# A change to a kernel

A Trainium2 kernel in raw Bass. Each change is traced through the code before it is run; then its result is given, and at the end why.

## The inputs

From the reference program:

~~~python
D_MODEL = 1024
BATCH = 1
SEQ = 256
DEPTH = 2
DEC_BATCH = 1
DEC_SEQ = 1024
PAST_LEN = 256
GRID_W = 64
N_HEADS = 16
HEAD_DIM = D_MODEL // N_HEADS
WIN_H = 8
WIN_W = 16
Q_BW = WIN_W
KEY_BW = 2 * WIN_W
CTX_QBLOCK = 128
D_FF = ((8 * D_MODEL // 3 + 255) // 256) * 256
N_BANDS = 16
PE_DIM = 1 + 2 * N_BANDS
FILT_W = 64
MOD_SHIFT = 0.05
DECAY_MIN = math.log(1e2) / 1.5
DECAY_MAX = math.log(1e2) / 0.3
N_HY = (DEPTH + 1) // 2
N_NA = DEPTH // 2
ALPHA = (2 * DEPTH) ** 0.25
BETA = (8 * DEPTH) ** -0.25
LN_EPS = 1e-5
kernel_name = "hyena_natten_deepnorm_dit_step"
_drawn_inputs = setup_inputs
def setup_inputs(seed: int = 0) -> dict:
    key = jax.random.key(seed)
    ks = iter(jax.random.split(key, 40))
    f32 = jnp.float32
    def nrm(shape, scale):
        return jax.random.normal(next(ks), shape, f32) * scale
    D = D_MODEL
    return {
        "x_prompt": nrm((BATCH, SEQ, D), 1.0),
        "x_sample": nrm((DEC_BATCH, DEC_SEQ, D), 1.0),
        "cache_k": nrm((DEC_BATCH, N_NA, N_HEADS, PAST_LEN, HEAD_DIM), 1.0),
        "cache_v": nrm((DEC_BATCH, N_NA, N_HEADS, PAST_LEN, HEAD_DIM), 1.0),
        "c": nrm((DEC_BATCH, D), 1.0),
        "c_ctx": nrm((D,), 1.0),
        "ada_w": nrm((DEPTH, D, 6 * D), 0.5 * D ** -0.5),
        "ada_b": nrm((DEPTH, 6 * D), 0.02),
        "ln1_g": 1.0 + nrm((DEPTH, D), 0.02),
        "ln1_b": nrm((DEPTH, D), 0.02),
        "ln2_g": 1.0 + nrm((DEPTH, D), 0.02),
        "ln2_b": nrm((DEPTH, D), 0.02),
        "ffn_w_in": nrm((DEPTH, D, 2 * D_FF), D ** -0.5),
        "ffn_w_out": nrm((DEPTH, D_FF, D), BETA * D_FF ** -0.5),
        "hy_w_in": nrm((N_HY, D, 3 * D), D ** -0.5),
        "hy_sconv_w": nrm((N_HY, 3, 3 * D), 3 ** -0.5),
        "hy_sconv_b": nrm((N_HY, 3 * D), 0.02),
        "hy_pe_w1": nrm((N_HY, PE_DIM, FILT_W), PE_DIM ** -0.5),
        "hy_pe_b1": nrm((N_HY, FILT_W), 0.02),
        "hy_pe_w2": nrm((N_HY, FILT_W, FILT_W), FILT_W ** -0.5),
        "hy_pe_b2": nrm((N_HY, FILT_W), 0.02),
        "hy_pe_w3": nrm((N_HY, FILT_W, 2 * D), FILT_W ** -0.5),
        "hy_sin_freq": 1.0 + nrm((N_HY, 2, FILT_W), 0.1),
        "hy_decay": jax.random.uniform(next(ks), (N_HY, 2 * D), f32, DECAY_MIN, DECAY_MAX),
        "hy_bias": nrm((N_HY, D), 1.0),
        "hy_w_out": nrm((N_HY, D, D), BETA * D ** -0.5),
        "na_w_qkv": nrm((N_NA, D, 3 * D), D ** -0.5),
        "na_rpb": nrm((N_NA, N_HEADS, 2 * WIN_H - 1, 2 * WIN_W - 1), 0.1),
        "na_w_out": nrm((N_NA, D, D), BETA * D ** -0.5),
    }
def setup_inputs(seed=0):
    import zlib
    import numpy as np
    out = dict(_drawn_inputs(seed))
    spreads = {}
    factors = {'cache_k': 8.0, 'cache_v': 7.547, 'na_rpb': 64.0}
    for name, (base, spread) in spreads.items():
        noise = np.random.default_rng([zlib.crc32(name.encode()), seed]).standard_normal(out[name].shape)
        drawn = base * np.exp(spread * noise) if base else spread * noise
        out[name] = __import__('jax').numpy.asarray(drawn.astype(out[name].dtype))
    for name, factor in factors.items():
        out[name] = (out[name] * factor).astype(out[name].dtype)
    return out
~~~

## The kernel

This version passes the check below. Parts that the changes do not touch are left out, as marked.

~~~python
import concourse.bass as bass
from concourse import mybir
from collections import namedtuple
from contextlib import ExitStack
import math
import numpy as np
F32 = mybir.dt.float32
F32R = mybir.dt.float32r
BF16 = mybir.dt.bfloat16
ALU = mybir.AluOpType
ACT = mybir.ActivationFunctionType
AX = mybir.AxisListType
D = 1024
KT = D // 128
LS, LP = 1024, 256
TOK = LS + LP
CHUNKS = ((0, 512), (512, 1024), (1024, TOK))
# ... lines 18 to 20 left out
NH, HD = 16, 64
# ... lines 22 to 24 left out
FILT, PE_DIM = 64, 33
TWO_PI_HI = 6.28125
TWO_PI_LO = 2 * math.pi - TWO_PI_HI
MAGIC = 12582912.0
MASKED = -1e30
RPB_H, RPB_W = 23, 63
BANDS = (0, 8, 24, 32)
# ... lines 32 to 37 stand in the diff
    with ctx:
        names = [0]
        def sb(name, shape, dt=F32, where=ctx):
            names[0] += 1
            return where.enter_context(nc.sbuf_tensor(f"{name}_{names[0]}", shape, dt))
        def sem(name, where=ctx):
            names[0] += 1
            if where is ctx:
                return ctx.enter_context(nc.semaphore(f"{name}_{names[0]}"))
            handle = nc.alloc_semaphore(f"{name}_{names[0]}")
            stage_sems.append(handle)
            return handle
# ... lines 50 to 58 left out
        ident = sb("ident", [128, 128])
        meanw = sb("meanw", [128, 128])
        par = sb("par", [128, 268])
# ... lines 62 to 64 left out
        adab = par[:, 168:268]
        mod = sb("mod", [128, 100, 2])
        silc = sb("silc", [128, 8, 2])
# ... lines 68 to 70 left out
        base_a = (nc.sbuf_base + 31) // 32 * 32
        a_h = sb("a_hi", [128, KT, TOK], F32R)
        a_l = sb("a_lo", [128, KT, TOK], F32R)
        base_w = (nc.sbuf_base + 31) // 32 * 32
        raw = sb("w_raw", [128, 2, 1024])
# ... lines 76 to 79 left out
        spec = dram("spec", (10, 128, 2, D))
# ... lines 81 to 89 left out
        w_hi, w_split, w_used = sem("w_hi"), sem("w_split"), sem("w_used")
# ... lines 91 to 93 left out
        def load_entry(sp, c, src, i=None, n=0, width=1024):
            if c >= 2:
                sp.wait_ge(w_split, at(c - 1, i, n))
            sp.dma_start(raw[:, c % 2, 0:width], src).then_inc(w_loaded[c % 2], 16)
# ... lines 98 to 105 left out
        def split_lo(pool, c, i=None, n=0, width=1024):
            s = c % 2
            pool.wait_ge(w_hi, at(c + 1, i, n))
            pool.tensor_tensor(wl[:, s, 0:width], raw[:, s, 0:width], wh[:, s, 0:width].bitcast(F32),
                               ALU.subtract).then_inc(w_split, 1)
# ... lines 111 to 118 left out
        def wsrc(w):
            return t["w_all"][w, :, :]
        def blocked(ap):
            return ap.rearrange("p (j r c) -> p r j c", j=4, c=16)
        def modulation(dve, done, layer, sc, sh, ln):
            m0 = layer * 48
            scale, shift = mod[:, m0 + sc * 8:m0 + sc * 8 + 8, :], mod[:, m0 + sh * 8:m0 + sh * 8 + 8, :]
            dve.tensor_scalar(aff[:, 0, :, :], scale, 1.0, None, ALU.add).then_inc(done, 1)
# ... lines 127 to 129 left out
            else:
                g = ln_p[:, ln, :].unsqueeze(2).to_broadcast([128, 8, 2])
                b = ln_p[:, ln + 1, :].unsqueeze(2).to_broadcast([128, 8, 2])
                dve.tensor_tensor(aff[:, 1, :, :], aff[:, 0, :, :], b, ALU.mult).then_inc(done, 1)
                dve.wait_ge(done, 2)
                dve.tensor_tensor(aff[:, 1, :, :], aff[:, 1, :, :], shift, ALU.add).then_inc(done, 1)
                dve.tensor_tensor(aff[:, 0, :, :], aff[:, 0, :, :], g, ALU.mult).then_inc(done, 1)
                dve.tensor_scalar(axs[:, :, :], ln_p[:, ln:ln + 2, :], ALPHA, None, ALU.mult).then_inc(done, 1)
# ... lines 138 to 140 left out
        with stage() as st:
# ... lines 142 to 144 left out
            def place(name, at_byte, shape, dt=F32):
                return nc.alloc_sbuf_tensor_at(f"{name}_f", shape, dt, offset=at_byte).ap()
            X0, X1, REST = base, base + 40960, base + 81920
            pq_h = [place(f"pq_hi{b}", (X0, base_a)[b], [128, 10, 2, 256], F32R) for b in range(2)]
            pq_l = [place(f"pq_lo{b}", (X0, base_a)[b] + 20480, [128, 10, 2, 256], F32R) for b in range(2)]
# ... lines 150 to 171 stand in the diff
            acc_a = place("ada_acc", REST + 18432, [128, 24, 2])
            tail = [place(f"t_tail{b}", base_a + 40960 * b, [128, 10, D]) for b in range(2)]
# ... lines 174 to 190 stand in the diff
                                 "a_in", "cb_in", "cb_ok", "ad_ok")]
# ... lines 192 to 198 stand in the diff
                return pg[1][:, g % 2 * 512:g % 2 * 512 + 512]
            def basis_part(j, hl):
                return bas[j // 5][:, j % 5, hl, :]
# ... lines 202 to 206 left out
            def basis_width(j):
                return 1024 if j < 8 else 256
            def xk(k, hl):
                return xs[k // 4][:, k % 4, hl, :]
            def x_done(eng, k):
                eng.wait_ge((xl_p, xl_v)[k % 2], k // 2 + 1)
# ... lines 213 to 240 stand in the diff
                    q, j = s // 10, s % 10
# ... lines 242 to 248 stand in the diff
                            load_x(k)
                    if 32 <= s <= 35:
                        sp.wait_ge(dft, s)
                        load_x(s - 28)
# ... lines 253 to 271 stand in the diff
                    for cc in range(2):
                        for role in range(3):
                            j = 3 * cc + role
                            load_entry(sp, ei + 2 + j, wsrc(i * 6 + (ei + 2 + j)), i, 6)
# ... lines 276 to 289 left out
            def _(pool):
                pool.memset(meanw[:, :], 1.0 / D)
                pool.memset(eps[:, :], EPS)
                def basis_lo(j):
                    w = basis_width(j)
                    pool.wait_ge(w_hi, j + 1)
                    pool.tensor_tensor(basis_part(j, 1)[:, 0:w], raw[:, j % 2, 0:w], basis_part(j, 0)[:, 0:w].bitcast(F32),
                                       ALU.subtract).then_inc(w_split, 1)
                def pq_low(g):
# ... lines 299 to 313 stand in the diff
                            pq_low(g)
                def x_low(k):
                    pool.wait_ge(xm_ok, k + 1)
                    pool.tensor_tensor(xk(k, 1), xr[k // 4][:, k % 4, 1, :], xk(k, 0).bitcast(F32),
                                       ALU.subtract).then_inc(xl_p, 1)
# ... lines 319 to 325 left out
            @block.scalar
            def _(act):
# ... lines 328 to 349 stand in the diff
                def odd_half(s):
# ... lines 351 to 357 stand in the diff
                    act.wait_ge(x_in[k], 16)
                    if k >= 4:
                        act.wait_ge(dft, 28 + k)
                    for p, (p0, p1) in enumerate(PARTS):
# ... lines 362 to 389 stand in the diff
                        window(g)
                        if g % 10:
# ... lines 392 to 400 left out
                def high(i, cc, r):
                    b0, b1, src = TR[r]
                    act.wait_ge(tr, 1 + i * 6 + (3 * cc + r + 1))
# ... lines 404 to 411 stand in the diff
                            j = 3 * cc + role
                            if role == 2:
# ... lines 414 to 417 left out
                            if role == 0:
                                act.wait_ge(tr, 1 + i * 6 + 3 * cc)
                                dst = za
                            elif role == 1:
                                act.wait_ge(x0_out, 1 + i * 32 + 16 * cc)
                                dst = zb
                            else:
                                act.wait_ge(s_out, i * 32 + (16 * cc + 16))
                                act.wait_ge(fold, i * 2 + (cc + 1))
                                dst = zb
                            tile = conv_p[:, i * 6 + j:i * 6 + j + 1, :]
                            act.activation(dst[:, :], pg[j % 2][:, 0:TOK], ACT.Identity,
                                           scale=tile[:, 0, 1:2], bias=tile[:, 0, 3:4]).then_inc(z_ok, 1)
                        high(i, cc, 2)
# ... lines 432 to 457 stand in the diff
                def generate(g):
# ... lines 459 to 482 stand in the diff
                    r = xr[k // 4][:, k % 4, 1, :]
                    for p, (p0, p1) in enumerate(PARTS):
                        ins = dve.tensor_scalar(r[:, p0:p1], r[:, p0:p1], aff[:, 0, k, p:p + 1], aff[:, 1, k, p:p + 1],
                                                ALU.mult, ALU.add)
                    ins.then_inc(xm_ok, 1)
                    if k % 2:
                        dve.wait_ge(xm_ok, k + 1)
                        dve.tensor_tensor(xk(k, 1), r, xk(k, 0).bitcast(F32), ALU.subtract).then_inc(xl_v, 1)
                for g in range(10):
                    generate(g)
                for s in range(40):
# ... lines 494 to 503 stand in the diff
                    if q == 3:
                        for k in X_AFTER.get(j, ()):
                            x_low(k)
                def low(i, cc, r):
                    b0, b1, src = TR[r]
                    dve.wait_ge(th_ok, i * 6 + (3 * cc + r + 1))
                    cs = slice(i * 256 + 128 * cc, i * 256 + 128 * cc + 128)
                    dve.tensor_tensor(t_l[:, b0:b1, cs], src[:, 0:128 * (b1 - b0)].rearrange("p (b c) -> p b c", c=128),
                                      t_h[:, b0:b1, cs].bitcast(F32), ALU.subtract).then_inc(tl_ok, 1)
                def ada_rows(tiles):
                    for n in tiles:
                        if n == 0:
                            dve.wait_ge(cb_ok, 1)
                        dve.wait_ge(a_in[n % 2], 16 * (n // 2) + 16)
                        for q in range(2):
                            if n or q:
                                dve.wait_ge(ad_ok, 2 * n + q)
                            dve.tensor_tensor_reduce(out=junk, in0=awr[n % 2], in1=cb[:, q, :].rearrange("p (a k) -> p a k", k=128),
                                                     scale=1.0, scalar=0.0, op0=ALU.mult, op1=ALU.add,
                                                     accum_out=acc_a[:, n, q:q + 1]).then_inc(ad_ok, 1)
                for i in range(4):
                    for cc in range(2):
                        for role in range(3):
# ... lines 527 to 536 left out
                            ins.then_inc(cst, 1)
                            dve.wait_ge(cst, i * 6 + (j + 1))
                            for n, (p0, p1) in enumerate(PARTS):
                                ins = dve.scalar_tensor_tensor(z[:, p0:p1 - 1], src[:, p0 + 1:p1], w[:, 0, 2:3],
                                                               z[:, p0:p1 - 1], ALU.mult, ALU.add)
                            ins.then_inc(conv, 1)
                            if role == 1:
                                dve.wait_ge(conv, 1 + i * 6 + (j + 1))
                                dve.tensor_tensor(zb[:, :], zb[:, :], za[:, :], ALU.mult).then_inc(s_ok, 1)
                                dve.wait_ge(s_ok, i * 2 + (cc + 1))
                                for p0, p1 in PARTS:
# ... lines 548 to 550 left out
                                    ins = dve.tensor_tensor(za[:, p0 + h:p1], zb[:, p0:p0 + h], back, ALU.subtract)
                                ins.then_inc(fold, 1)
# ... lines 553 to 557 left out
                        if i == 3 and cc == 0:
                            dve.wait_ge(ad_ok, 48)
                            dve.tensor_tensor(mod[:, 16:40, :], acc_a[:, :, :],
# ... lines 561 to 585 stand in the diff
                        pe.wait_ge(pl_ok, 10 * q + 10)
                    if s == 30:
                        pe.sem_inc(w_used, 10)
                    if q == 0:
                        pe.wait_ge(w_split, j + 1)
                    if s >= 3:
                        pe.wait_ge(spec_ev, 1 + s - 2)
# ... lines 593 to 595 left out
                    for side in range(2):
                        for k in range(ntaps):
                            blk = (side * ntaps + k) * 128
                            for term, (w, x) in enumerate(((wh_j, ph), (wh_j, pl), (wl_j, ph))):
                                last = pe.matmul(bank(s)[:, 256 * side:256 * side + 256], w[:, blk:blk + 128],
                                                 x[:, first[side] + k, j % 2, :], start=k == 0 and term == 0,
# ... lines 602 to 622 stand in the diff
                    transform(s)
                pe.sem_inc(tr, 1)
                pe.wait_ge(spec_ev, 41)
                pe.wait_ge(mod_ok, 1)
                def transposes(r):
                    b0, b1, dst = TR[r]
# ... lines 629 to 632 left out
                for i in range(4):
                    for cc in range(2):
                        for role in range(3):
                            j = 3 * cc + role
                            pe.wait_ge(w_split, i * 6 + (ei + j + 1))
# ... lines 638 to 660 left out
        with stage() as st:
            base = (nc.sbuf_base + 31) // 32 * 32
            sb("arena_c", [128, 25600], F32, st)
            def place(name, at_byte, shape, dt=F32):
                return nc.alloc_sbuf_tensor_at(f"{name}_c", shape, dt, offset=base + at_byte).ap()
# ... lines 666 to 678 left out
            pf = [st.enter_context(nc.psum_tensor(f"ps_fw{g}", [128, 2048], F32)) for g in range(2)]
# ... lines 680 to 976 left out
            c_in, z_out = [[sem(f"{n}{j}", st) for j in range(2)] for n in ("c_in", "z_out")]
# ... lines 978 to 1205 left out
                def place(name, at_byte, shape, dt=F32):
                    return nc.alloc_sbuf_tensor_at(f"{name}_l{layer}", shape, dt, offset=base + at_byte).ap()
# ... lines 1208 to 1236 left out
                    sem(n, st) for n in ("cb_in", "cb_ok", "aw_in", "ad_ok", "aw_in2", "ad_ok2", "md_ok", "md_r")]
# ... lines 1238 to 1256 left out
                def bank(n, w):
                    return pg[n % 4 // 3][:, n % 4 % 3 * 512:n % 4 % 3 * 512 + w]
# ... lines 1259 to 1293 left out
                    def load_row(n, r):
                        sp.wait_ge(ad_ok2, at(2 * n + 1, r, 20))
                        sp.dma_start(aw[:, :], t["ada_t"][at(32 + n, r, 10), :, :]).then_inc(aw_in2, 16)
# ... lines 1297 to 1849 left out
            def place(name, at_byte, shape, dt=F32):
                return nc.alloc_sbuf_tensor_at(names_of(name), shape, dt, offset=base + at_byte).ap()
# ... lines 1852 to 2169 left out
def host_layout(inputs):
# ... lines 2171 to 2183 left out
    out["cvec"] = np.stack([g["c"][0], g["c_ctx"]], -1).reshape(8, 128, 2).transpose(1, 0, 2)
    conv = np.concatenate([g["hy_sconv_w"][0], g["hy_sconv_b"]], 0).reshape(4, 3, 8, 128)[:, [1, 2, 0]]
    conv = conv.transpose(3, 2, 1, 0).reshape(128, 96)
    ln = np.stack([g[n][l] for l in range(2) for n in ("ln1_g", "ln1_b", "ln2_g", "ln2_b")]).reshape(8, 8, 128)
# ... lines 2188 to 2200 stand in the diff
        order = np.concatenate([np.arange(0, n, 2), np.arange(1, n, 2)])
        tt = np.linspace(0.0, 1.0, n, dtype=f)[:, None]
        w = (f(2.0 * math.pi / n) * np.arange(n, dtype=f))[:, None]
# ... lines 2204 to 2220 left out
    fwd = []
# ... lines 2222 to 2227 left out
        cas, cms, even = np.cos(x) + np.sin(x), np.cos(x) - np.sin(x), (m % 2 == 0)[None]
# ... lines 2229 to 2288 left out
~~~

## The check

Each version is built for the chip and then run in the instruction-level simulator with its race detector on. The run must end, and the outputs must be finite and agree with the reference within bounds. A version can fail by a data race, a semaphore race, a deadlock, NaN or inf, wrong values, a read of memory that it has not written, or a refusal by the build. The simulator fills memory that was never written with NaN and refuses most reads of bytes that still belong to an earlier tile. The race detector takes semaphore waits and drains, with what follows from them, as order. Queue order serves between TensorE's matmuls and transposes, except in the row-tile case below; on another engine it does not order a compute instruction's write after an earlier compute instruction's read, whatever the distance. It also counts as data races, when nothing orders them, two engines on one PSUM bank and 32-partition quadrant, reads included; two matmuls from different row tiles of one tiling mode into one bank and quadrant; and two Pool instructions in which different Q7 cores both read or both write the same 16 partitions, the cores being counted from each operand's start partition. A wait on an engine's compute instruction covers its earlier compute instructions. Most reads of SBUF or PSUM bytes last written under another tensor's name are refused, padding included.

## Change 1, to the kernel above

~~~diff
--- before.py
+++ after.py
@@ -32,6 +32,7 @@
 BIAS_X = (16, 8, 8, 0)
 BIAS_T = (0, 1, 1, 2)
 SH1, SC1, G1, SH2, SC2, G2 = range(6)
+E_PE = 7
 E_FILT, E_IN, E_FWD, E_INV, E_OUT, E_FFN, E_QKV = 10, 24, 9, 16, 8, 6 * FC, 24
 def hyena_natten_step(nc, t):
     ctx = ExitStack()
@@ -150,22 +151,26 @@
             bas = [place(f"basis{b}", (X1, base_a + 40960)[b], [128, 5, 2, 1024], F32R) for b in range(2)]
             xs = [place(f"x_split{b}", (X0, X1)[b], [128, 4, 2, TOK], F32R) for b in range(2)]
             xr = [place(f"x_raw{b}", (X0, X1)[b], [128, 4, 2, TOK]) for b in range(2)]
-            adw = [place("ada_early", base_a, [128, 8, 1024]), place("ada_early2", X1 + 8192, [128, 8, 1024])]
-            feats, arg, cyc, hd = [place(n, base_a + 61440 + 5120 * b, [p, TOK])
-                                   for b, (n, p) in enumerate((("feats", PE_DIM), ("arg", FILT), ("cyc", FILT), ("hd", FILT)))]
+            feats, arg, cyc, hd, hd2 = [place(n, base_a + 5120 * b, [p, TOK])
+                                        for b, (n, p) in enumerate((("feats", PE_DIM), ("arg", 128), ("cyc", 128),
+                                                                    ("hd", FILT), ("hd2", 128)))]
+            w1 = place("pe_w1", base_a + 25600, [PE_DIM, FILT])
+            w2 = place("pe_w2", base_a + 26112, [FILT, 128])
+            adw = place("ada_early", base_a + 26624, [128, E_PE, 1024])
+            gaps = [base_a + 66560 + 4096 * n for n in range(4)]
+            w3h, w3l = [[place(f"{n}{b}", gaps[2 * v + b], [128, 2, 256], F32R) for b in range(2)]
+                        for v, n in enumerate(("w3_hi", "w3_lo"))]
+            odd = [place(f"odd{b}", gaps[b] + 2048, [128, 256]) for b in range(2)]
             win = place("win", base_w + 8192, [128, 2, 2, 256])
             pq = place("pq", base_w + 12288, [128, 2, 2, 256])
-            w3 = place("pe_w3", base_w + 16384, [FILT, 2, 2, 256])
+            w3 = place("pe_w3", base_w + 16384, [128, 2, 2, 256])
             dec = place("dec", base_w + 20480, [128, 2, 2, 256])
-            hd2 = place("hd2", REST, [FILT, TOK])
-            gout = place("gout", REST + 5120, [128, 4, 2, 256])
-            odd = place("odd", REST + 13312, [128, 2, 256])
-            hdb = place("hdb", REST + 15360, [FILT, 2, 128])
-            negt = place("negt", REST + 16384, [128, 10])
-            cvec = place("cvec", REST + 16448, [128, 8, 2])
-            w1 = place("pe_w1", REST + 16512, [PE_DIM, FILT])
-            w2 = place("pe_w2", REST + 16768, [FILT, FILT])
-            fcol = place("fcol", REST + 17024, [FILT, 4])
+            hs = place("hd_split", REST, [128, TOK], F32R)
+            gout = place("gout", REST + 5120, [128, 2, 2, 256])
+            negt = place("negt", REST + 9216, [128, 10])
+            cvec = place("cvec", REST + 9280, [128, 8, 2])
+            fcol = place("fcol", REST + 9344, [128, 4])
+            acc_e = place("ada_acc_e", REST + 9376, [128, 16 - E_PE, 2])
             za = place("za", REST, [128, TOK])
             zb = place("zb", REST + 5120, [128, TOK])
             cb = place("silu_c", REST + 10240, [128, 2, 1024])
@@ -174,17 +179,21 @@
             awr = [tail[b][:, 0:8, 896:1024] for b in range(2)]
             junk = tail[0][:, 0:8, 768:896]
             pg = [st.enter_context(nc.psum_tensor(f"ps_in{g}", [128, 1536], F32)) for g in range(2)]
-            pt = st.enter_context(nc.psum_tensor("ps_tr", [128, 512], F32))
-            pa = st.enter_context(nc.psum_tensor("ps_ad", [128, 512], F32))
-            m_in, c_in, hdb_ok, mlp_mm, arg_ok, dve_s, hd_ok = [
-                sem(n, st) for n in ("m_in", "c_in", "hdb_ok", "mlp_mm", "arg_ok", "dve_s", "hd_ok")]
+            pta = st.enter_context(nc.psum_tensor("ps_tr", [128, 1024], F32))
+            pt, pa = pta[:, 0:512], pta[:, 512:1024]
+            pe_ad = pg[1][:, 1024:1024 + 2 * E_PE]
+            m_in, c_in, cv_in, ng_in, mlp_mm, arg_ok, dve_s, silc_ok, sin_ok, hs_hi, hs_ok, w3_hi, w3_ok, zero = [
+                sem(n, st) for n in ("m_in", "c_in", "cv_in", "ng_in", "mlp_mm", "arg_ok", "dve_s", "silc_ok", "sin_ok", "hs_hi", "hs_ok",
+                                     "w3_hi", "w3_ok", "zero")]
+            er_in = [sem(f"er_in{b}", st) for b in range(2)]
+            er_ok = sem("er_ok", st)
             f_w = [sem(f"f_w{b}", st) for b in range(2)]
-            g_out = [sem(f"g_out{b}", st) for b in range(4)]
-            ag_in = [sem(f"ag_in{b}", st) for b in range(8)]
+            g_out = [sem(f"g_out{b}", st) for b in range(2)]
+            ag_in = [sem(f"ag_in{b}", st) for b in range(E_PE)]
             x_in = [sem(f"x_in{k}", st) for k in range(KT)]
-            dec_ok, pe_k, win_ok, ker_ok, pq_ok, ph_ok, pl_ok, dft, odd_ok, spec_ev, pe_c, mod_ok = [
-                sem(n, st) for n in ("dec_ok", "pe_k", "win_ok", "ker_ok", "pq_ok", "ph_ok", "pl_ok", "dft", "odd_ok", "spec_ev",
-                                 "pe_c", "mod_ok")]
+            dec_ok, pe_k, win_ok, ker_ok, pq_v, pq_p, ph_ok, pl_ok, dft, odd_ok, spec_ev, pe_c, mod_ok = [
+                sem(n, st) for n in ("dec_ok", "pe_k", "win_ok", "ker_ok", "pq_v", "pq_p", "ph_ok", "pl_ok", "dft", "odd_ok",
+                                 "spec_ev", "pe_c", "mod_ok")]
             coef, xh_ok, xm_ok, xl_p, xl_v = [sem(n, st) for n in ("coef", "xh_ok", "xm_ok", "xl_p", "xl_v")]
             z_ok, conv, cst, s_ok, fold, tr, th_ok, tl_ok, s_out, x0_out, a_in, cb_in, cb_ok, ad_ok = [
                 sem(n, st) for n in ("z_ok", "conv", "cst", "s_ok", "fold", "tr", "th_ok", "tl_ok", "s_out", "x0_out",
@@ -192,7 +201,14 @@
             a_in = [a_in, sem("a_in1", st)]
             block = st.enter_context(nc.Block())
             TR = ((0, 4, pt), (4, 8, pa), (8, 10, pt))
-            ps_mlp = pg[1]
+            HALVES = ((0, 640), (640, TOK))
+            MLP = (((0, 512), (512, 640)), ((640, 1024), (1024, TOK)))
+            ROWS_AT = range(9, 9 + 2 * (16 - E_PE))
+            def made_pq(eng, g):
+                if g < 20:
+                    eng.wait_ge(pq_v, g + 1)
+                else:
+                    eng.wait_ge(pq_p, g - 19)
             def bank(s):
                 return pg[0][:, s % 3 * 512:s % 3 * 512 + 512]
             def gbank(g):
@@ -213,28 +229,33 @@
             X_AFTER = {1: (0,), 2: (1,), 4: (2,), 5: (3,), 7: (4,), 9: (5, 6, 7)}
             @block.sync
             def _(sp):
-                for dst, src in ((feats[:, :], t["feats"]), (w1[:, :], t["pe_w1"]), (w2[:, :], t["pe_w2"]),
-                                 (fcol[:, :], t["fcol"])):
+                for dst, src in ((feats[:, :], t["feats"]), (w1[:, :], t["pe_w1"]), (fcol[:, :], t["fcol"]),
+                                 (w2[:, :], t["pe_w2"])):
                     sp.dma_start(dst, src).then_inc(m_in, 16)
-                for dst, src in ((cvec[:, :, :], t["cvec"]), (negt[:, :], t["negt"]), (par[:, :], t["par"]),
-                                 (ident[:, :], t["ident"])):
-                    sp.dma_start(dst, src).then_inc(c_in, 16)
                 def load_gen(q):
                     sp.dma_start(w3[:, q % 2, :, :], t["pe_w3"][q, :, :, :]).then_inc(f_w[q % 2], 16)
                     sp.dma_start(dec[:, q % 2, :, :], t["dec"][q, :, :, :]).then_inc(f_w[q % 2], 16)
-                def load_early(b):
-                    sp.dma_start(adw[b // 4][:, 2 * (b % 4):2 * (b % 4) + 2, :],
-                                 t["ada"][2 * b:2 * b + 2, :, :].rearrange("a p k -> p a k")).then_inc(ag_in[b], 16)
+                def load_early(m):
+                    sp.dma_start(adw[:, m, :], t["ada"][m, :, :]).then_inc(ag_in[m], 16)
+                def load_row(n):
+                    sp.dma_start(raw[:, n % 2, :], t["ada_e"][n, :, :]).then_inc(er_in[n % 2], 16)
                 def load_x(k):
                     sp.dma_start(xr[k // 4][:, k % 4, 1, :], t["x"][k, :, :]).then_inc(x_in[k], 16)
+                sp.dma_start(cvec[:, :, :], t["cvec"]).then_inc(cv_in, 16)
+                load_early(0)
                 load_gen(0)
-                for b in range(4):
-                    load_early(b)
+                load_early(1)
+                sp.dma_start(cb[:, :, :], t["crow"]).then_inc(cb_in, 16)
+                sp.dma_start(negt[:, :], t["negt"]).then_inc(ng_in, 16)
+                load_early(2)
+                load_early(3)
                 load_entry(sp, 0, wsrc(0))
+                for m in range(4, E_PE):
+                    load_early(m)
                 load_entry(sp, 1, wsrc(1))
-                for b in range(4, 8):
-                    load_early(b)
                 load_gen(1)
+                for dst, src in ((par[:, :], t["par"]), (ident[:, :], t["ident"])):
+                    sp.dma_start(dst, src).then_inc(c_in, 16)
                 for j in range(2, 10):
                     load_entry(sp, j, wsrc(j)[:, 0:basis_width(j)], width=basis_width(j))
                 for s in range(40):
@@ -242,7 +263,15 @@
                     if s in (2, 12):
                         sp.wait_ge(pe_k, 10 * q + 10)
                         sp.wait_ge(win_ok, 10 * q + 10)
+                        sp.wait_ge(w3_ok, q + 1)
                         load_gen(q + 2)
+                    if s == 8:
+                        sp.wait_ge(w_split, 10)
+                        load_row(0)
+                        load_row(1)
+                    if s > 9 and s in ROWS_AT and s % 2 == 0 and s // 2 - 3 < 16 - E_PE:
+                        sp.wait_ge(er_ok, s - 8)
+                        load_row(s // 2 - 3)
                     if s == 30:
                         sp.wait_ge(dft, 30)
                         for k in range(4):
@@ -253,19 +282,19 @@
                     sp.wait_ge(spec_ev, 1 + s + 1)
                     a = j // 2
                     for side, tile in enumerate((a, 4 + (a ^ 1)) if j < 8 else (8, 9)):
-                        sp.dma_start(spec[tile, :, j % 2, 256 * q:256 * q + 256], gout[:, s % 4, side, :]).then_inc(g_out[s % 4], 16)
-                    if s == 20:
+                        sp.dma_start(spec[tile, :, j % 2, 256 * q:256 * q + 256], gout[:, s % 2, side, :]).then_inc(g_out[s % 2], 16)
+                    if s == 28:
+                        sp.wait_ge(er_ok, 2 * (16 - E_PE))
                         load_entry(sp, ei, wsrc(ei))
                         load_entry(sp, ei + 1, wsrc(ei + 1))
-                for b in range(4):
-                    sp.wait_ge(g_out[b], 320)
+                for b in range(2):
+                    sp.wait_ge(g_out[b], 640)
                 sp.sem_inc(x0_out, 1)
                 def load_ada(n):
                     if n >= 2:
                         sp.wait_ge(ad_ok, 2 * n - 2)
                     sp.dma_start(awr[n % 2], t["ada_t"][n, :, :].rearrange("p (a k) -> p a k", k=128)).then_inc(a_in[n % 2], 16)
                 sp.wait_ge(dft, 40)
-                sp.dma_start(cb[:, :, :], t["crow"]).then_inc(cb_in, 16)
                 load_ada(0)
                 load_ada(1)
                 for i in range(4):
@@ -299,15 +328,38 @@
                     pool.wait_ge(ph_ok, g + 1)
                     pool.tensor_tensor(pq_l[g // 10 % 2][:, g % 10, :, :], pq[:, g % 2, :, :],
                                        pq_h[g // 10 % 2][:, g % 10, :, :].bitcast(F32), ALU.subtract).then_inc(pl_ok, 1)
-                basis_lo(0)
+                def pq_make(g):
+                    if g < 20:
+                        return
+                    pool.wait_ge(ker_ok, g + 1)
+                    pool.wait_ge(pl_ok, g - 1)
+                    pool.tensor_tensor(pq[:, g % 2, 0, :], win[:, g % 2, 0, :], win[:, g % 2, 1, :], ALU.add)
+                    pool.tensor_tensor(pq[:, g % 2, 1, :], win[:, g % 2, 0, :], win[:, g % 2, 1, :],
+                                       ALU.subtract).then_inc(pq_p, 1)
+                def w3_low(q):
+                    pool.wait_ge(w3_hi, q + 1)
+                    pool.tensor_tensor(w3l[q % 2], w3[:, q % 2, :, :], w3h[q % 2].bitcast(F32), ALU.subtract).then_inc(w3_ok, 1)
+                def hidden_low(h):
+                    c0, c1 = HALVES[h]
+                    pool.wait_ge(hs_hi, h + 1)
+                    pool.tensor_tensor(hs[64:128, c0:c1], hd2[64:128, c0:c1], hs[64:128, c0:c1].bitcast(F32),
+                                       ALU.subtract).then_inc(hs_ok, 1)
+                w3_low(0)
+                hidden_low(0)
+                hidden_low(1)
                 for g in range(10):
                     pq_low(g)
-                    if g == 7:
-                        basis_lo(1)
+                    if g in (1, 7):
+                        basis_lo(g // 7)
+                    if g == 4:
+                        w3_low(1)
                 for s in range(30):
                     if s < 8:
                         basis_lo(s + 2)
+                    if s in (8, 18):
+                        w3_low(s // 10 + 2)
                     for g in made_in(s):
+                        pq_make(g)
                         if g % 10:
                             pq_low(g - 1)
                         if g % 10 == 9:
@@ -328,22 +380,27 @@
                 def basis_hi(j):
                     w = basis_width(j)
                     act.wait_ge(w_loaded[j % 2], 16 * (j // 2) + 16)
-                    if j == 1:
-                        act.wait_ge(pe_c, 16)
+                    if j == 5:
+                        act.wait_ge(pe_c, E_PE)
                     act.activation(basis_part(j, 0)[:, 0:w], raw[:, j % 2, 0:w], ACT.Copy).then_inc(w_hi, 1)
                 def decay(q):
                     act.wait_ge(f_w[q % 2], 32 * (q // 2) + 32)
                     act.activation(dec[:, q % 2, :, :], dec[:, q % 2, :, :], ACT.Abs).then_inc(dec_ok, 1)
                     act.wait_ge(dec_ok, q + 1)
+                def w3_high(q):
+                    act.wait_ge(f_w[q % 2], 32 * (q // 2) + 32)
+                    if q >= 2:
+                        act.wait_ge(pe_k, 10 * q - 10)
+                    act.activation(w3h[q % 2], w3[:, q % 2, :, :], ACT.Copy).then_inc(w3_hi, 1)
                 def window(g):
                     if g >= 2:
-                        act.wait_ge(pq_ok, g - 1)
+                        made_pq(act, g - 2)
                     act.activation(win[:, g % 2, :, :], dec[:, g // 10 % 2, :, :], ACT.Exp,
                                    scale=negt[:, g % 10:g % 10 + 1]).then_inc(win_ok, 1)
                 def pq_high(g):
-                    act.wait_ge(pq_ok, g + 1)
+                    made_pq(act, g)
                     if g == 10:
-                        act.wait_ge(pe_c, 16)
+                        act.wait_ge(pe_c, E_PE)
                     if g >= 20 and g % 10 == 0:
                         act.wait_ge(dft, g - 10)
                     act.activation(pq_h[g // 10 % 2][:, g % 10, :, :], pq[:, g % 2, :, :], ACT.Copy).then_inc(ph_ok, 1)
@@ -351,7 +408,7 @@
                     act.wait_ge(dft, s + 1)
                     if s >= 2:
                         act.wait_ge(spec_ev, 1 + s - 1)
-                    act.activation(odd[:, s % 2, :], bank(s)[:, 256:512], ACT.Copy).then_inc(odd_ok, 1)
+                    act.activation(odd[s % 2], bank(s)[:, 256:512], ACT.Copy).then_inc(odd_ok, 1)
                 def x_high(k):
                     if k == 0:
                         act.wait_ge(coef, 5)
@@ -362,28 +419,41 @@
                         ins = act.activation(xk(k, 0)[:, p0:p1], xr[k // 4][:, k % 4, 1, p0:p1], ACT.Identity,
                                              scale=aff[:, 0, k, p:p + 1], bias=aff[:, 1, k, p:p + 1])
                     ins.then_inc(xh_ok, 1)
-                act.wait_ge(c_in, 64)
-                act.activation(silc[:, :, :], cvec[:, :, :], ACT.Silu).then_inc(hd_ok, 1)
-                act.wait_ge(arg_ok, 1)
-                act.activation(hd[:, :], arg[:, :], ACT.Sin).then_inc(hd_ok, 1)
-                basis_hi(0)
-                act.wait_ge(arg_ok, 2)
-                act.activation(hd2[:, :], arg[:, :], ACT.Sin).then_inc(hd_ok, 1)
-                act.wait_ge(hd_ok, 3)
-                act.activation(hdb[:, 0, :], hd2[:, 0:128], ACT.Copy).then_inc(hd_ok, 1)
-                act.activation(hdb[:, 1, :], hd2[:, LS:LS + 128], ACT.Copy).then_inc(hd_ok, 1)
+                def sine(layer, h):
+                    c0, c1 = HALVES[h]
+                    act.wait_ge(arg_ok, 2 * layer + h + 1)
+                    if layer == 0:
+                        act.activation(hd[:, c0:c1], arg[0:FILT, c0:c1], ACT.Sin).then_inc(sin_ok, 1)
+                    else:
+                        act.activation(hd2[:, c0:c1], arg[:, c0:c1], ACT.Sin).then_inc(sin_ok, 1)
+                        act.wait_ge(sin_ok, 2 * layer + h + 1)
+                        act.activation(hs[:, c0:c1], hd2[:, c0:c1], ACT.Copy).then_inc(hs_hi, 1)
+                act.wait_ge(cv_in, 16)
+                act.activation(silc[:, :, :], cvec[:, :, :], ACT.Silu).then_inc(silc_ok, 1)
+                sine(0, 0)
+                sine(0, 1)
+                w3_high(0)
+                sine(1, 0)
+                act.wait_ge(cb_in, 16)
+                act.activation(cb[:, :, :], cb[:, :, :], ACT.Silu).then_inc(cb_ok, 1)
+                sine(1, 1)
+                act.wait_ge(ng_in, 16)
                 decay(0)
                 for g in range(10):
                     window(g)
                     if g:
                         pq_high(g - 1)
-                    if g == 8:
-                        basis_hi(1)
+                    if g in (2, 8):
+                        basis_hi(g // 8)
+                    if g == 5:
+                        w3_high(1)
                 pq_high(9)
                 for s in range(40):
                     q, j = s // 10, s % 10
                     if s < 8:
                         basis_hi(s + 2)
+                    if s in (8, 18):
+                        w3_high(q + 2)
                     if q < 3 and j == 0:
                         decay(q + 1)
                     for g in made_in(s):
@@ -404,8 +474,6 @@
                     act.activation(t_h[:, b0:b1, slice(i * 256 + 128 * cc, i * 256 + 128 * cc + 128)],
                                    src[:, 0:128 * (b1 - b0)].rearrange("p (b c) -> p b c", c=128),
                                    ACT.Copy).then_inc(th_ok, 1)
-                act.wait_ge(cb_in, 16)
-                act.activation(cb[:, :, :], cb[:, :, :], ACT.Silu).then_inc(cb_ok, 1)
                 for i in range(4):
                     for cc in range(2):
                         for role in range(3):
@@ -432,26 +500,28 @@
             @block.vector
             def _(dve):
                 dve.wait_ge(m_in, 64)
-                for layer, (b, q) in enumerate(((0, 2), (1, 3))):
-                    dve.wait_ge(mlp_mm, layer + 1)
-                    dve.tensor_scalar(arg[:, :], ps_mlp[0:FILT, 0:TOK], fcol[:, b:b + 1],
-                                      fcol[:, q:q + 1], ALU.add, ALU.mult).then_inc(dve_s, 1)
-                    dve.wait_ge(dve_s, 5 * layer + 1)
-                    dve.tensor_scalar(cyc[:, :], arg[:, :], 1.0 / (2 * math.pi), MAGIC, ALU.mult,
-                                      ALU.add).then_inc(dve_s, 1)
-                    dve.wait_ge(dve_s, 5 * layer + 2)
-                    dve.tensor_scalar(cyc[:, :], cyc[:, :], MAGIC, None, ALU.subtract).then_inc(dve_s, 1)
-                    dve.wait_ge(dve_s, 5 * layer + 3)
-                    dve.scalar_tensor_tensor(arg[:, :], cyc[:, :], -TWO_PI_HI, arg[:, :], ALU.mult,
-                                             ALU.add).then_inc(dve_s, 1)
-                    dve.wait_ge(dve_s, 5 * layer + 4)
-                    dve.scalar_tensor_tensor(arg[:, :], cyc[:, :], -TWO_PI_LO, arg[:, :], ALU.mult,
-                                             ALU.add).then_inc(dve_s, 1)
-                    dve.wait_ge(dve_s, 5 * layer + 5)
-                    dve.tensor_scalar(arg[:, :], arg[:, :], 3.1415925, -3.1415925, ALU.min,
-                                      ALU.max).then_inc(arg_ok, 1)
-                dve.wait_ge(hd_ok, 5)
-                dve.memset(hdb[:, :, 0:1], 0.0).then_inc(hdb_ok, 1)
+                def phase(layer, h):
+                    n, p = 2 * layer + h, (FILT, 128)[layer]
+                    c0, c1 = HALVES[h]
+                    a, c = arg[0:p, c0:c1], cyc[0:p, c0:c1]
+                    if layer:
+                        dve.wait_ge(sin_ok, h + 1)
+                    dve.wait_ge(mlp_mm, n + 1)
+                    dve.tensor_scalar(a, pg[0][0:p, c0:c1], fcol[0:p, layer:layer + 1],
+                                      fcol[0:p, layer + 2:layer + 3], ALU.add, ALU.mult).then_inc(dve_s, 1)
+                    dve.wait_ge(dve_s, 5 * n + 1)
+                    dve.tensor_scalar(c, a, 1.0 / (2 * math.pi), MAGIC, ALU.mult, ALU.add).then_inc(dve_s, 1)
+                    dve.wait_ge(dve_s, 5 * n + 2)
+                    dve.tensor_scalar(c, c, MAGIC, None, ALU.subtract).then_inc(dve_s, 1)
+                    dve.wait_ge(dve_s, 5 * n + 3)
+                    dve.scalar_tensor_tensor(a, c, -TWO_PI_HI, a, ALU.mult, ALU.add).then_inc(dve_s, 1)
+                    dve.wait_ge(dve_s, 5 * n + 4)
+                    dve.scalar_tensor_tensor(a, c, -TWO_PI_LO, a, ALU.mult, ALU.add).then_inc(dve_s, 1)
+                    dve.wait_ge(dve_s, 5 * n + 5)
+                    dve.tensor_scalar(a, a, 3.1415925, -3.1415925, ALU.min, ALU.max).then_inc(arg_ok, 1)
+                for layer in range(2):
+                    for h in range(2):
+                        phase(layer, h)
                 dve.sem_inc(spec_ev, 1)
                 dve.sem_inc(conv, 1)
                 dve.sem_inc(tl_ok, 1)
@@ -459,24 +529,41 @@
                     dve.wait_ge(win_ok, g + 1)
                     dve.wait_ge(pe_k, g + 1)
                     ker = win[:, g % 2, :, :].rearrange("p a b -> p (a b)")
-                    dve.scalar_tensor_tensor(ker, ker, 0.05, gbank(g), ALU.add, ALU.mult).then_inc(ker_ok, 1)
+                    if g % 10 in (0, 8):
+                        dve.scalar_tensor_tensor(ker, ker, 0.05, gbank(g), ALU.add, ALU.mult).then_inc(zero, 1)
+                        dve.wait_ge(zero, g // 10 * 2 + g % 10 // 8 + 1)
+                        dve.memset(win[0:1, g % 2, 1, :], 0.0).then_inc(ker_ok, 1)
+                    else:
+                        dve.scalar_tensor_tensor(ker, ker, 0.05, gbank(g), ALU.add, ALU.mult).then_inc(ker_ok, 1)
+                    if g >= 20:
+                        return
                     dve.wait_ge(ker_ok, g + 1)
                     if g >= 2:
                         dve.wait_ge(pl_ok, g - 1)
                     dve.tensor_tensor(pq[:, g % 2, 0, :], win[:, g % 2, 0, :], win[:, g % 2, 1, :], ALU.add)
                     dve.tensor_tensor(pq[:, g % 2, 1, :], win[:, g % 2, 0, :], win[:, g % 2, 1, :],
-                                      ALU.subtract).then_inc(pq_ok, 1)
+                                      ALU.subtract).then_inc(pq_v, 1)
+                def early_row(n):
+                    r, q = n // 2, n % 2
+                    if n == 0:
+                        dve.wait_ge(cb_ok, 1)
+                    else:
+                        dve.wait_ge(er_ok, n)
+                    if q == 0:
+                        dve.wait_ge(er_in[r % 2], 16 * (r // 2) + 16)
+                    dve.tensor_tensor_reduce(out=pta[:, :], in0=raw[:, r % 2, :], in1=cb[:, q, :], scale=1.0, scalar=0.0,
+                                             op0=ALU.mult, op1=ALU.add, accum_out=acc_e[:, r, q:q + 1]).then_inc(er_ok, 1)
                 def combine(s):
                     j = s % 10
-                    if s >= 4:
-                        dve.wait_ge(g_out[s % 4], 32 * (s // 4))
+                    if s >= 2:
+                        dve.wait_ge(g_out[s % 2], 32 * (s // 2))
                     dve.wait_ge(odd_ok, s + 1)
                     even = bank(s)[:, 0:256]
-                    dve.tensor_tensor(gout[:, s % 4, 0, :], even, odd[:, s % 2, :], ALU.add)
+                    dve.tensor_tensor(gout[:, s % 2, 0, :], even, odd[s % 2], ALU.add)
                     if j % 2 == 0:
-                        ins = dve.tensor_tensor(gout[:, s % 4, 1, :], even, odd[:, s % 2, :], ALU.subtract)
+                        ins = dve.tensor_tensor(gout[:, s % 2, 1, :], even, odd[s % 2], ALU.subtract)
                     else:
-                        ins = dve.scalar_tensor_tensor(gout[:, s % 4, 1, :], even, -1.0, odd[:, s % 2, :], ALU.mult, ALU.add)
+                        ins = dve.scalar_tensor_tensor(gout[:, s % 2, 1, :], even, -1.0, odd[s % 2], ALU.mult, ALU.add)
                     ins.then_inc(spec_ev, 1)
                 def x_low(k):
                     dve.wait_ge(xh_ok, k + 1)
@@ -494,10 +581,17 @@
                     q, j = s // 10, s % 10
                     for g in made_in(s):
                         generate(g)
-                    if s == 20:
-                        dve.wait_ge(pe_c, 16)
-                        dve.tensor_tensor(mod[:, 0:16, :], pa[:, 0:32].rearrange("p (a b) -> p a b", b=2),
-                                          adab[:, 0:16].unsqueeze(2).to_broadcast([128, 16, 2]), ALU.add).then_inc(mod_ok, 1)
+                    if s in ROWS_AT:
+                        early_row(s - ROWS_AT[0])
+                    if s == ROWS_AT[-1] + 1:
+                        dve.wait_ge(pe_c, E_PE)
+                        dve.wait_ge(c_in, 32)
+                        dve.wait_ge(er_ok, len(ROWS_AT))
+                        dve.tensor_tensor(mod[:, 0:E_PE, :], pe_ad.rearrange("p (a b) -> p a b", b=2),
+                                          adab[:, 0:E_PE].unsqueeze(2).to_broadcast([128, E_PE, 2]), ALU.add)
+                        dve.tensor_tensor(mod[:, E_PE:16, :], acc_e[:, :, :],
+                                          adab[:, E_PE:16].unsqueeze(2).to_broadcast([128, 16 - E_PE, 2]),
+                                          ALU.add).then_inc(mod_ok, 1)
                         dve.wait_ge(mod_ok, 1)
                         modulation(dve, coef, 0, SC1, SH1, None)
                     combine(s)
@@ -561,25 +655,38 @@
                                               adab[:, 16:40].unsqueeze(2).to_broadcast([128, 24, 2]), ALU.add)
             @block.tensor
             def _(pe):
-                def early_tile(m):
-                    if m == 0:
-                        pe.wait_ge(hd_ok, 1)
-                    w = adw[m // 8][:, m % 8, :]
-                    pe.wait_ge(ag_in[m // 2], 16)
-                    for k in range(8):
-                        last = pe.matmul(pa[:, 2 * m:2 * m + 2], w[:, k * 128:k * 128 + 128], silc[:, k, :],
+                def early_part(m, h):
+                    if m == 0 and h == 0:
+                        pe.wait_ge(silc_ok, 1)
+                    if h == 0:
+                        pe.wait_ge(ag_in[m], 16)
+                    for k in range(4 * h, 4 * h + 4):
+                        last = pe.matmul(pe_ad[:, 2 * m:2 * m + 2], adw[:, m, k * 128:k * 128 + 128], silc[:, k, :],
                                          start=k == 0, stop=k == 7)
-                    last.then_inc(pe_c, 1)
+                    if h:
+                        last.then_inc(pe_c, 1)
+                def hidden(layer, h):
+                    if layer:
+                        pe.wait_ge(sin_ok, h + 1)
+                    for c0, c1 in MLP[h]:
+                        if layer == 0:
+                            last = pe.matmul(pg[0][0:FILT, c0:c1], w1[:, :], feats[:, c0:c1], start=True, stop=True)
+                        else:
+                            last = pe.matmul(pg[0][:, c0:c1], w2[:, :], hd[:, c0:c1], start=True, stop=True)
+                    last.then_inc(mlp_mm, 1)
                 def taps(g):
                     q, n = g // 10, g % 10
                     if n == 0:
-                        pe.wait_ge(f_w[q % 2], 32 * (q // 2) + 32)
+                        pe.wait_ge(w3_ok, q + 1)
+                    if g in (0, 4):
+                        pe.wait_ge(hs_ok, g // 4 + 1)
                     if g >= 2:
                         pe.wait_ge(ker_ok, g - 1)
-                    fwd = hd2[:, n * 128:n * 128 + 128]
-                    bwd = hdb[:, n // 8, :] if n in (0, 8) else fwd
-                    pe.matmul(gbank(g)[:, 0:256], fwd, w3[:, q % 2, 0, :], start=True, stop=True)
-                    pe.matmul(gbank(g)[:, 256:512], bwd, w3[:, q % 2, 1, :], start=True, stop=True).then_inc(pe_k, 1)
+                    for way in range(2):
+                        for term, w in enumerate((w3h, w3l)):
+                            last = pe.matmul(gbank(g)[:, 256 * way:256 * way + 256], hs[:, n * 128:n * 128 + 128],
+                                             w[q % 2][:, way, :], start=term == 0, stop=term == 1)
+                    last.then_inc(pe_k, 1)
                 def transform(s):
                     q, j = s // 10, s % 10
                     if j == 0:
@@ -602,21 +709,17 @@
                                                  stop=k == ntaps - 1 and term == 2)
                     last.then_inc(dft, 1)
                 pe.wait_ge(m_in, 64)
-                for c0, c1 in CHUNKS:
-                    last = pe.matmul(ps_mlp[0:FILT, c0:c1], w1[:, :], feats[:, c0:c1], start=True, stop=True)
-                last.then_inc(mlp_mm, 1)
-                for m in range(4):
-                    early_tile(m)
-                pe.wait_ge(hd_ok, 2)
-                for c0, c1 in CHUNKS:
-                    last = pe.matmul(ps_mlp[0:FILT, c0:c1], w2[:, :], hd[:, c0:c1], start=True, stop=True)
-                last.then_inc(mlp_mm, 1)
-                pe.wait_ge(hdb_ok, 1)
+                hidden(0, 0)
+                hidden(0, 1)
+                early_part(0, 0)
+                hidden(1, 0)
+                early_part(0, 1)
+                early_part(1, 0)
+                hidden(1, 1)
+                early_part(1, 1)
                 for g in range(10):
                     taps(g)
-                    if 1 <= g <= 6:
-                        early_tile(2 * g + 2)
-                        early_tile(2 * g + 3)
+                    early_part(2 + g // 2, g % 2)
                 for s in range(40):
                     for g in made_in(s):
                         taps(g)
@@ -2188,13 +2291,17 @@
     out["par"] = np.concatenate([conv, ln.transpose(2, 0, 1).reshape(128, 64), cols(g["hy_bias"][0]),
                                  cols(g["ada_b"].reshape(-1)), np.zeros((128, 4), f)], 1)
     out["ident"] = np.eye(128, dtype=f)
-    out["ada"] = g["ada_w"][0][:, :2048].reshape(8, 128, 16, 128).transpose(2, 1, 0, 3).reshape(16, 128, 1024)
+    early = g["ada_w"][0][:, :2048]
+    out["ada"] = early.reshape(8, 128, 16, 128).transpose(2, 1, 0, 3).reshape(16, 128, 1024)[:E_PE]
+    out["ada_e"] = early.T.reshape(16, 128, 1024)[E_PE:]
     rows = np.concatenate([g["ada_w"][0][:, 2048:], g["ada_w"][1]], 1).T.reshape(80, 128, 1024)
     out["ada_t"] = np.concatenate([rows, np.zeros((3, 128, 1024), f)])
     out["crow"] = np.broadcast_to(np.stack([g["c"][0], g["c_ctx"]]), (128, 2, 1024))
-    out["pe_w1"], out["pe_w2"] = g["hy_pe_w1"][0], g["hy_pe_w2"][0]
-    out["fcol"] = np.stack([g["hy_pe_b1"][0], g["hy_pe_b2"][0], g["hy_sin_freq"][0, 0], g["hy_sin_freq"][0, 1]], 1)
-    out["pe_w3"] = g["hy_pe_w3"][0].reshape(FILT, 2, 4, 256).transpose(2, 0, 1, 3)
+    out["pe_w1"], out["pe_w2"] = g["hy_pe_w1"][0], np.concatenate([g["hy_pe_w2"][0]] * 2, 1)
+    fcol = np.stack([g["hy_pe_b1"][0], g["hy_pe_b2"][0], g["hy_sin_freq"][0, 0], g["hy_sin_freq"][0, 1]], 1)
+    out["fcol"] = np.concatenate([fcol] * 2, 0)
+    w3 = g["hy_pe_w3"][0].reshape(FILT, 2, 4, 256).transpose(2, 0, 1, 3)
+    out["pe_w3"] = np.concatenate([w3] * 2, 1)
     out["dec"] = np.broadcast_to(g["hy_decay"][0].reshape(2, 4, 256).transpose(1, 0, 2)[:, None], (4, 128, 2, 256))
     feats, negt = [], []
     for n in (LS, LP):
~~~

### Trace

1. Hunks in order.
- Constant `E_PE = 7`.
- SBUF placement: `feats..hd2` move to base_a+0..25600, `w1`, `w2`, `adw` (7 tiles of 4096 B), `w3h/w3l/odd` in `gaps`; `hs`, `gout` (now 2 slots), `negt`, `cvec`, `fcol`, `acc_e` in REST.
- PSUM: `pt`, `pa` become halves of `pta`; `pe_ad` is in `pg[1]` columns 1024-1037. New semaphores; `pq_ok` splits into `pq_v`, `pq_p`.
- Helpers `HALVES`, `MLP`, `ROWS_AT`, `made_pq`.
- SP: new load order, row loads through `raw`, `g_out` on two slots, early `cb` load.
- Pool: `pq_make` for g>=20, `w3_low`, `hidden_low`.
- ACT: `sine`, `w3_high`, earlier `cb` Silu.
- DVE: `phase`, `memset` of win row 0, `early_row`, `mod` from two sources.
- PE: `early_part`, `hidden`, split `taps`.
- Host: `ada`, `ada_e`, doubled `w2`, `fcol`, `w3`.

2. Bytes at base_a. Five 5120 B tiles end at 25600; `w1` 256 B to 25856; `w2` at 26112 takes 512 B to 26624; `adw` 7·4096=28672 ends at 55296. `pq_h[1]` covers 0..20480, `pq_l[1]` 20480..40960, `bas[1]` 40960..81920. `a_h`+`a_l` take 2·40960=81920, so all fits. Each `bas[1]` part is [2,1024] words: j=5 at 40960..49152, j=6 to 57344, j=7 to 65536, j=8 to 73728, j=9 to 81920. Parts 8 and 9 use 256 columns: j=8 hi 65536..66560, lo 69632..70656; j=9 hi 73728..74752, lo 77824..78848. Gaps at 66560, 70656, 74752, 78848, each 3072 B wide. `w3h` is 2·256·4=2048, `odd` 1024 at gap+2048 for gaps 0 and 1: total 3072 exactly. They fit without overlap.

3. Are `bas[1]` parts 5 and 6 safe over `adw` 26624..55296? `basis_hi(5)` waits `pe_c >= 7`, and PE raises `pe_c` after each m's second half; all seven must finish. Low parts follow w_hi. `pq_h[1]` is first written at g=10 after `pe_c >= 7`; it covers 0..20480: feats, arg, cyc, hd. `pq_l[1]` covers 20480..40960: hd2, w1, w2 and adw. Readers: `hidden` by PE precedes pe_c; hd2 is read by ACT copies and Pool `hidden_low`, before taps through hs_ok. `pq_high(10)` follows `made_pq(10)`, from DVE after pe_k. All close. The last `pe_c`: `early_part(2+g//2, g%2)` for g=9 gives (6,1): m=2..6, total 7 with m=0,1. Good.

4. REST layout. `hs` 0..5120, `gout` 5120+2·2·256·4=4096 → 9216, `negt` 40 B → 9256, `cvec` 9280+64=9344, `fcol` 16 → 9360, `acc_e` 9376+9·2·4=72 → 9448. `cb` sits at 10240..18432, `acc_a` at 18432. `za` 0..5120 and `zb` 5120..10240 come later; zb overlaps gout/acc_e/negt. The `x0_out` increment follows `g_out >= 640` on both, 20 steps ·32=640. za's write waits `tr`, after all transforms. No collision with the early cb.

5. X1 region: the old `adw` second tile at X1+8192 disappears, so basis part 1 no longer needs a wait. X1 bas[0] is written by ACT with no prior user. `xs[1]` at X1 is later loaded with `dft` waits; unchanged.

6. PSUM. `pg[0]` has banks 0-2, used for MLP: columns 0..1280. `bank(s)` reuses those in transforms. MLP half 0: (0,512),(512,640); half 1: (640,1024),(1024,1280). Bank 1 carries half 0's 512..640 and half 1's 640..1024. Does PE write bank 1 for half 1 while DVE reads 512..640 of half 0? `hidden(0,0)` and `hidden(0,1)` issue back to back: PE then raises mlp_mm to 1 and writes columns 640..1024 in bank 1 with no wait for DVE, while DVE `phase(0,0)` waits only `mlp_mm >= 1` and reads `pg[0][0:64, 0:640]`, i.e. bank 0 and bank 1, partitions 0-63.

7. Is there any order? `hidden(0,1)` has `layer` 0, so `if layer:` skips its wait. The only earlier PE wait is `m_in >= 64`. DVE's `phase(0,0)` tensor_scalar waits `m_in` and `mlp_mm >= 1`. PE's matmul of half 1 into columns 640..1024 follows the increment on the same queue, so it is unordered with DVE's read of 512..640 in the same bank and quadrants 0 and 1. The Trainium skill's PSUM page states that a TensorE write and a VectorE read of one bank and 32-partition quadrant at once raise a collision, disjoint columns included. The constants should be checked: 512 fp32 per bank, and `pg[0]` is [128,1536], exactly three banks with start at a bank boundary. HALVES splits at 640, inside bank 1 (512..1023). So does the conflict stand?

8. Testing for order by another path: DVE's read of half 0 could be ordered before PE's write by a PE wait on a DVE product or on something that follows it; between the two `hidden` calls there is no wait. It could be ordered after the write if DVE waited `mlp_mm >= 2`; it waits n+1=1. A matmul wait on `mlp_mm` covers earlier PE instructions, not later ones. No line closes it. The same holds in layer 1: `hidden(1,0)` waits `sin_ok >= 1`, and writes bank 1 columns 512..640 while DVE `phase(0,1)` reads 640..1280 in banks 1 and 2; sin_ok 1 comes from ACT after arg_ok 1, before phase(0,1) has necessarily read. DVE then `phase(0,1)` waits mlp_mm>=2, already reached. A second unordered pair. Also `hidden(1,1)` writes bank 1 columns 640..1024 after sin_ok 2, with phase(1,0) reading 512..640 after mlp_mm 3.

9. Timing of the first pair: matmul half 0's last part is 128 columns, then half 1's first is 384 columns in bank 1, immediately after. DVE starts its 640-column read as mlp_mm reaches 1; bank 0 is read first, but the detector takes order, not time, and fp32 matmuls are slow, so the instructions overlap in practice too.

10. Remaining places. `early_row` writes `pta[:, :]`, 1024 fp32, two banks; later rows wait `er_ok >= n`. `pt`/`pa` transposes come after `spec_ev >= 41` and `mod_ok`, so ordered. `pe_ad` occupies `pg[1]` bank 2, while `gbank` uses banks 0 and 1 only; DVE reads it after `pe_c >= 7`.

11. ROWS_AT is range(9,27), 18 entries for nine rows by two. SP at s=10 waits `er_ok >= 2` and loads row 2; s=24 loads row 9? The condition `s//2-3 < 9` stops at s=22, row 8. Row 0 is read by n=0,1. Loads into `raw` after `w_split >= 10` are ordered; entries ei and ei+1 wait `er_ok >= 18` at s=28.

12. `generate` zeroes row 0 of win for g%10 in (0,8): zero counts g//10·2+0+1 or +2, matching 1..8. For g>=20 Pool makes pq after `ker_ok`; its two `tensor_tensor` write different halves, both waiting `pl_ok >= g-1`. `hs` rows 64-127 hold the residual, paired with duplicated w3 on 128 rows; fwd plus low give the split product.

13. Weighing: the certain fault is bank 1 of `pg[0]` shared by the halves, at the first MLP stage, with no order between PE's half 1 write and DVE's half 0 read. It comes earlier than any other place. The forecast is a PSUM bank conflict reported as a data race.

Verdict before the run: it fails with a data race (chance of passing: 6 in 100).

### Result

The version failed with a data race.

~~~text
PsumBankConflict: PSUM bank conflict (core 0): DVE READ(ps_in0) and the earlier PE WRITE(ps_in0) both use PSUM bank 1, partitions 0-31, and nothing orders them: the earlier instruction is PE instruction #3 and engine DVE is only synchronized with PE instructions through #2.
Prior Instruction I-2149 :  PE Matmult out=[dt.float32@ps_in0_set+640:[[1536, 64], [1, 384]]] in=[dt.float32@feats_f_59_set+640:[[1280, 33], [1, 384]], dt.float32@pe_w1_f_64_set:[[64, 33], [1, 64]]] start_tensor_calc=True stop_tensor_calc=True tile_size=(64, 64) tile_position=(0, 0) 
Current Instruction I-1263 : DVE TensorScalarPtr wait:S[mlp_mm_26]>=1 out=[dt.float32@arg_f_60_set:[[1280, 64], [1, 640]]] in=[dt.float32@ps_in0_set:[[1536, 64], [1, 640]], dt.float32@fcol_f_81_set:[[4, 64], [1, 1]], dt.float32@fcol_f_81_set+2:[[4, 64], [1, 1]]] op0=AluOpType.add reverse0=False op1=AluOpType.mult reverse1=False apply_transpose=False is_tensor_scalar_addr=False is_scalar_tensor_tensor=False is_tensor_tensor_scan=False negate_second_output=False  update:S[dve_s_28]++1
~~~

## Trying a fix

Steps 6 to 8 found this fault: PE instruction #3 is `hidden(0, 1)` writing `ps_in0` columns 640 to 1023, and DVE waits only `mlp_mm` >= 1 before reading columns 0 to 639, so both use bank 1. The halves must meet at bank boundary 512.

~~~diff
--- before.py
+++ after.py
@@ -202,6 +202,6 @@
             block = st.enter_context(nc.Block())
             TR = ((0, 4, pt), (4, 8, pa), (8, 10, pt))
-            HALVES = ((0, 640), (640, TOK))
-            MLP = (((0, 512), (512, 640)), ((640, 1024), (1024, TOK)))
+            HALVES = ((0, 512), (512, TOK))
+            MLP = (((0, 512),), ((512, 1024), (1024, TOK)))
             ROWS_AT = range(9, 9 + 2 * (16 - E_PE))
             def made_pq(eng, g):
@@ -257,5 +257,5 @@
                 for dst, src in ((par[:, :], t["par"]), (ident[:, :], t["ident"])):
                     sp.dma_start(dst, src).then_inc(c_in, 16)
-                for j in range(2, 10):
+                for j in range(2, 8):
                     load_entry(sp, j, wsrc(j)[:, 0:basis_width(j)], width=basis_width(j))
                 for s in range(40):
@@ -266,4 +266,6 @@
                         sp.wait_ge(w3_ok, q + 1)
                         load_gen(q + 2)
+                    if s in (1, 2):
+                        load_entry(sp, s + 7, wsrc(s + 7)[:, 0:basis_width(s + 7)], width=basis_width(s + 7))
                     if s == 8:
                         sp.wait_ge(w_split, 10)
@@ -346,6 +348,8 @@
                                        ALU.subtract).then_inc(hs_ok, 1)
                 w3_low(0)
+                pool.wait_ge(w3_ok, 1)
                 hidden_low(0)
                 hidden_low(1)
+                pool.wait_ge(hs_ok, 2)
                 for g in range(10):
                     pq_low(g)
~~~

Half 0 keeps bank 0 and half 1 banks 1 and 2; `sin_ok` orders their reuse, and `taps(4)` already waits for half 1. Two hidden faults are mended too: `hidden_low` starts at partition 64, so its Q7 cores clash with unordered full-height Pool work; and two `gout` slots likely deadlock `combine(2)` against SP's load of entry 9 before any store. Left-out lines remain the risk. Chance of passing: 73 in 100.

The patched version passed the check.

The pass confirms that the split at 512 cures the bank conflict; the patched version was not run on a chip. "must meet at bank boundary 512" is too strong: separate banks, or a PE wait on the earlier read, would do as well. The even halves become 512 and 768 columns. The Pool waits and the moved loads of entries 8 and 9 were not tested alone, and the deadlock behind the latter is a guess at left-out lines.

## Why change 1 failed

The rule goes by bank and 32-partition quadrant, not by column; the check applies it and the Trainium skill's PSUM page gives it. A semaphore increment covers only the matmuls up to the one that carries it.

The earlier kernel raised `mlp_mm` once after all three chunks, and its second layer waited `hd_ok` 2, after the whole first-layer read.

On a chip an overlap raises `PSUM_COLLISION` and reads return wrong data, so the fault is real; whether these two overlap in time was not run.

The trace in hindsight. Steps 6 to 8 decided it and hold. Step 9's "overlap in practice too" was a guess, not run. Step 8's further pairs, `hidden(1, 0)` against `phase(0, 1)` and `hidden(1, 1)` against `phase(1, 0)`, were real by the code; in the patched version the split at 512 removes both.

The trace left two things untested: whether `hidden_low`, starting at partition 64, is ordered against the Pool work on all partitions around it, and whether two `gout` slots, with `combine(2)` waiting for `g_out`, can stall SP while it still loads entries 2 to 9 ahead of its stores. The first is a race by the printed lines: no wait orders `hidden_low(0)` after `w3_low(0)`, and different Q7 cores serve partitions 64 to 127 in the two. The second is a likely hang that rests partly on left-out lines. The run did not show either one by itself.

To carry over. When one PSUM result is split into pieces with a semaphore each, check that no piece's reader shares a bank and 32-partition quadrant with another piece's matmul, or that a wait orders the two, whichever comes first. A bank holds 512 fp32 columns.
